# A change to a kernel

A Trainium2 kernel in raw Bass. Each change is traced through the code before it is run; then its result is given, and at the end why.

## The inputs

From the reference program:

~~~python
D_MODEL = 1024
BATCH = 1
SEQ = 256
DEPTH = 2
CONV_CH = D_MODEL // 2
CONV_WIDTH = 31
NSA_HEADS = 8
NSA_KV_HEADS = 2
HEAD_DIM = (D_MODEL // 2) // NSA_HEADS
CMP_BLOCK = 32
CMP_STRIDE = 16
CMP_HIDDEN = 256
SEL_BLOCK = 64
SEL_TOP_N = 16
WINDOW = 512
Q_BLOCK = 128
FORCE_SCORE = 1e4
SHORT_CONV_WIDTH = 3
MEM_LEN = 256
XA_HEADS = 4
XA_HEAD_DIM = D_MODEL // XA_HEADS
N_GROUPS = 4
EXPERTS_PER_GROUP = 8
N_EXPERTS = N_GROUPS * EXPERTS_PER_GROUP
EXPERT_HIDDEN = D_MODEL // 2
EXPERT_TOP_K = 2
DISPATCH_ROWS = 256
DN_ALPHA = (2 * DEPTH) ** 0.25
DN_BETA = (8 * DEPTH) ** -0.25
LN_EPS = 1e-5
NEG_INF = -1e30
KV_COLS = NSA_KV_HEADS * HEAD_DIM
EVEN_SPLIT_SIZES = (CONV_CH, CONV_CH, NSA_HEADS * HEAD_DIM, KV_COLS, KV_COLS, KV_COLS, KV_COLS, KV_COLS, KV_COLS, 3 * NSA_HEADS)
EVEN_IN_COLS = sum(EVEN_SPLIT_SIZES)
kernel_name = 'hybrid_conformer_nsa_shortconv_hmoe'
~~~

The reference program's inputs, by name, type and shape:

~~~text
x: float32 [1, 256, 1024]
mem: float32 [1, 256, 1024]
mem_wk: float32 [1024, 1024]
mem_wv: float32 [1024, 1024]
ev_w_in: float32 [1, 1024, 2328]
ev_conv_w: float32 [1, 31, 512]
ev_conv_b: float32 [1, 512]
ev_cnorm_g: float32 [1, 512]
ev_cnorm_b: float32 [1, 512]
ev_cmp_pe_k: float32 [1, 32, 64]
ev_cmp_w1_k: float32 [1, 2048, 256]
ev_cmp_w2_k: float32 [1, 256, 64]
ev_cmp_pe_v: float32 [1, 32, 64]
ev_cmp_w1_v: float32 [1, 2048, 256]
ev_cmp_w2_v: float32 [1, 256, 64]
ev_w_out: float32 [1, 1024, 1024]
od_w_in: float32 [1, 1024, 3072]
od_conv_w: float32 [1, 3, 1024]
od_w_out: float32 [1, 1024, 1024]
ln_mix_g: float32 [2, 1024]
ln_mix_b: float32 [2, 1024]
xa_wq: float32 [2, 1024, 1024]
xa_wo: float32 [2, 1024, 1024]
ln_xa_g: float32 [2, 1024]
ln_xa_b: float32 [2, 1024]
moe_wg: float32 [2, 1024, 4]
moe_bg: float32 [2, 4]
moe_we: float32 [2, 1024, 4, 8]
moe_be: float32 [2, 4, 8]
moe_w1: float32 [2, 32, 1024, 512]
moe_w3: float32 [2, 32, 1024, 512]
moe_w2: float32 [2, 32, 512, 1024]
ln_ffn_g: float32 [2, 1024]
ln_ffn_b: float32 [2, 1024]
~~~

## The kernel

This version passes the check below. Parts that the changes do not touch are left out, as marked.

~~~python
import math
from contextlib import ExitStack
import concourse.bass as bass
from concourse import mybir
F32 = mybir.dt.float32
BF16 = mybir.dt.bfloat16
U32 = mybir.dt.uint32
I32 = mybir.dt.int32
ACT = mybir.ActivationFunctionType
ALU = mybir.AluOpType
AX = mybir.AxisListType.X
P = 128
D = 1024
S = 256
TT = S // P
KC = D // P
DEPTH = 2
# ... lines 18 to 26 left out
NG = 4
EPG = 8
NE = NG * EPG
CAP = 32
Q = 4
# ... lines 32 to 39 left out
ALPHA = (2 * DEPTH) ** 0.25
# ... lines 41 to 46 left out
class Steps:
    def __init__(self, eng, sem):
        self.eng, self.sem, self.n = eng, sem, 0
    def mark(self, ins):
        ins.then_inc(self.sem, 1)
        self.n += 1
        return self.n
    def wait(self, n=None):
        self.eng.wait_ge(self.sem, self.n if n is None else n)
    def do(self, ins):
        self.mark(ins)
        self.wait()
def program(nc, T, out):
    ctx = ExitStack()
    with ctx:
        def sb(name, shape, dt=F32):
            return ctx.enter_context(nc.sbuf_tensor(name, shape, dt))
        def sem(name):
            return ctx.enter_context(nc.semaphore(name))
# ... lines 66 to 80 left out
        xT = sb("xT", [P, KC, S])
# ... lines 82 to 98 left out
        scr = sb("scr", [P, 2, S])
# ... lines 100 to 102 left out
        ones = sb("ones", [P, P])
# ... lines 104 to 110 left out
        half = sb("half", [P, TT])
        iota = sb("iota", [P, S + 1])
        eps = sb("eps", [P, 1])
        round_caps = sb("round_caps", [P, ROUNDS])
        u = sb("u", [P, S])
        rows1, rows2 = u[:, 0:P], u[0:C_ALL, P:2 * P]
        cw = sb("cw", [P, TAPS * CC])
        cols = sb("cols", [P, C_ALL])
# ... lines 119 to 124 stand in the diff
        topi = sb("topi", [P, TT, 2, 8], U32)
        topf = sb("topf", [P, TT, 2, 8])
        other = sb("other", [P, TT, NG])
        e01 = sb("e01", [P, TT, 2, NE])
        rs = sb("rs", [P, 8, TT])
        mask = sb("mask", [P, TT, NE])
        place = sb("place", [P, TT, NE])
        gate = sb("gate", [P, TT, NE])
        beyond = sb("beyond", [NE, ROUNDS])
        units_of = sb("units_of", [NE, 1])
        units = sb("units", [1, DEPTH, 2, NE + 1], I32)
        def carve(t, shapes):
            flat = t[:].rearrange({3: "p a b -> p (a b)", 4: "p a b c -> p (a b c)", 5: "p a b c d -> p (a b c d)"}[len(t.shape)])
            at, found = 0, []
            for names, sizes in shapes:
# ... lines 140 to 142 left out
                v_ = flat[:, at:at + n]
# ... lines 144 to 148 left out
        xgT, hid, hidT, th, glu, y, comb, disp, dispg = carve(xT, [
# ... lines 150 to 156 left out
        bn = sb("bn", [P, TT, Q, 6])
        mv = sb("mv", [P, TT, 2])
        rstd = sb("rstd", [P, TT, 1])
# ... lines 160 to 162 left out
        banks = [ctx.enter_context(nc.psum_tensor(f"bank{i}", [P, 512], F32)) for i in range(8)]
# ... lines 164 to 174 left out
        small_loaded = sem("small_loaded")
        bias_loaded = sem("bias_loaded")
# ... lines 177 to 203 left out
        ln_rstd = sem("ln_rstd")
        n_ready = sem("n_ready")
# ... lines 206 to 210 left out
        x_ready = [sem(f"x_ready{t}") for t in range(TT)]
        xT_by_dve = sem("xT_by_dve")
        xT_by_act = sem("xT_by_act")
        gexp_in = sem("gexp_in")
        gexp = sem("gexp")
        eexp_in = sem("eexp_in")
# ... lines 217 to 222 stand in the diff
        units_ready = sem("units_ready")
        class Family:
            def __init__(self, name):
                self.hid_done = sem(f"{name}_hid_done")
                self.tanh_done = sem(f"{name}_tanh_done")
# ... lines 228 to 239 left out
        families = [Family(f"moe{L}") for L in range(DEPTH)]
        slot_of, slot_uses, slot_last = {}, [0] * SLOTS, [None] * SLOTS
        order = []
        bank_of, fills, rotation = {}, [0] * 8, [0]
# ... lines 244 to 246 left out
        def slot(key):
            return slot_ap(slot_of[key][0])
        def wait_loaded(eng, key):
            s, n = slot_of[key]
            eng.wait_ge(loaded[s], 16 * n)
        def claim(pe, key, bank=None):
            b = rotation[0] if bank is None else bank
            if bank is None:
                rotation[0] = (b + 1) % 8
            if fills[b]:
                pe.wait_ge(bank_drained[b], fills[b])
            fills[b] += 1
            bank_of[key] = (b, fills[b])
            return banks[b]
        def filled(ins, key):
            ins.then_inc(bank_filled[bank_of[key][0]], 1)
        def wait_filled(eng, key):
            b, n = bank_of[key]
            eng.wait_ge(bank_filled[b], n)
            return banks[b]
        def drained(ins, key):
            ins.then_inc(bank_drained[bank_of[key][0]], 1)
        def wait_drained(eng, key):
            b, n = bank_of[key]
            eng.wait_ge(bank_drained[b], n)
# ... lines 272 to 278 left out
        def _(sp):
# ... lines 280 to 331 left out
            for L in range(DEPTH):
# ... lines 333 to 380 left out
                for e in range((TURNS - 2) * SETS, NE - SETS):
                    next_expert(e, e % SETS)
                for e in range(NE - SETS, NE):
# ... lines 384 to 387 left out
                at[0] = slots[(NE - SETS) % SETS][0]
            for t in range(TT):
                for done, h in enumerate((1, 0)):
                    hh = slice(512 * h, 512 * (h + 1))
# ... lines 392 to 395 left out
        def _(pe):
            mm = nc.tensor.matmul
            used = [0]
            def release(ins, key):
                assert order[used[0]] == key, (order[used[0]], key)
                used[0] += 1
                ins.then_inc(weights_used, 1)
            def keep_warm(ps, n):
# ... lines 404 to 415 stand in the diff
                    if h == 0:
                        keep_warm(ps, warm)
                        if key[0] == "n":
                            normal(key[1], t)
                    if key[0] == "x":
                        pe.wait_ge(x_loaded[t], 16)
                    for k in range(4):
                        cols_ = src[:, t, :].rearrange("p (q k) -> p k q", k=KC)[:, 4 * h + k, :]
                        ins = nc.tensor.transpose(ps[:, k * P:(k + 1) * P], cols_, ident[:, :])
                    filled(ins, (key, t, h))
            def transposed(key, src):
                for t in range(TT):
                    turned(key, src, t)
            AS_TURNED = [k for c in range(4) for k in (4 + c, c)]
# ... lines 430 to 436 stand in the diff
                for t in range(TT):
                    for h in range(2):
                        wait_drained(pe, (key, t, h))
            def by_weight(fresh, wkey, c0, rhs, ps, last):
                w = slot(wkey)[:, 0:KC * last].rearrange("p (k n) -> p k n", k=KC)
                for k in AS_TURNED:
                    if fresh is not None:
                        for t in range(TT):
# ... lines 445 to 451 stand in the diff
                    ws.append(slot(f"{name}{'ab'[h]}").rearrange("p (k n) -> p k n", k=KC))
                for t in range(TT):
                    for h in range(2):
                        ps = claim(pe, ("f", i, t, h))
                        for k in range(KC):
                            ins = mm(ps[:, :], oT[:, k, t * P:(t + 1) * P], ws[h][:, k, :], start=(k == 0), stop=(k == KC - 1))
# ... lines 458 to 463 stand in the diff
            def signal_release(key, tile):
                b, n = bank_of[tile]
                pe.wait_ge(bank_filled[b], n)
                release(pe.nop(), key)
            pe.wait_ge(zero_ready, 1)
# ... lines 469 to 471 left out
            for c in range(CC):
                ps = claim(pe, ("a", c))
                if c == 0:
                    keep_warm(ps, 4)
# ... lines 476 to 478 left out
                by_weight(None, "av", c * P, xT, ps[:, 0:S], 512)
            wait_loaded(pe, "ag")
            for c in range(CC):
                filled(by_weight(None, "ag", c * P, xT, banks[bank_of[("a", c)][0]][:, S:2 * S], 512), ("a", c))
# ... lines 483 to 485 left out
            ps = claim(pe, ("cols",))
            nc.tensor.transpose(ps[:, 0:TAPS * CC], rows1[0:TAPS * CC, :], ident[0:TAPS * CC, 0:TAPS * CC])
            filled(nc.tensor.transpose(ps[:, 128:128 + C_ALL], rows2[0:C_ALL, :], ident[0:C_ALL, 0:C_ALL]), ("cols",))
# ... lines 489 to 624 left out
            pe.wait_ge(small_loaded, 16 * 12)
# ... lines 626 to 641 left out
            for r in range(2):
                ps = claim(pe, ("sc", r))
                rr = slice(r * HD, (r + 1) * HD)
                for t in range(TT):
                    for c in range(CC):
                        ins = mm(ps[:, (t * CC + c) * 16:(t * CC + c) * 16 + NCMP], qT[rr, c, t * P:(t + 1) * P],
                                 k_cmpT[rr, c // 2, 0:NCMP], start=True, stop=True)
                filled(ins, ("sc", r))
# ... lines 650 to 654 left out
            signal_release("mv1", ("mv", 1, 1))
# ... lines 656 to 660 left out
                    scores(c + 1)
                if c > 0:
                    weigh(c - 1)
                attend(c)
            weigh(CC - 1)
            rotation[0] = 0
# ... lines 667 to 672 stand in the diff
                        for part in "chb":
                            wait_loaded(pe, f"od_{part}{h}")
                        for c in range(4):
                            ps = claim(pe, ("odc", 4 * h + c))
                            by_weight(2 if h == 0 and c == 0 else None, f"od_c{h}", c * P, xT, ps[:, 0:S], 512)
                            filled(by_weight(None, f"od_h{h}", c * P, xT, ps[:, S:2 * S], 512), ("odc", 4 * h + c))
                            ps = claim(pe, ("odb", 4 * h + c))
                            filled(by_weight(None, f"od_b{h}", c * P, xT, ps[:, 0:S], 512), ("odb", 4 * h + c))
                        signal_release(f"od_c{h}", ("odb", 4 * h + 3))
                        release(pe.nop(), f"od_h{h}")
# ... lines 683 to 689 stand in the diff
                    if j % 2 == 0:
                        wait_loaded(pe, wkey)
                    ps = claim(pe, ("xq", L, j))
                    for c in range(2):
                        ins = by_weight(3 * L if j + c == 0 else None, wkey, ((2 * j + c) % 4) * P, xT, ps[:, c * S:(c + 1) * S], 512)
                    filled(ins, ("xq", L, j))
                    if j % 2:
                        signal_release(wkey, ("xq", L, j))
                def xscores(h):
                    wait_drained(pe, ("xq", L, h))
                    ps = claim(pe, ("xs", L, h))
                    for t in range(TT):
                        for c in range(2):
                            ins = mm(ps[:, t * S:(t + 1) * S], qxT[:, 2 * h + c, t * P:(t + 1) * P],
                                     mem_kT[:, 2 * h + c, :], start=(c == 0), stop=(c == 1))
                    filled(ins, ("xs", L, h))
                def xattend(h):
                    pe.wait_ge(prob_ready, 2 * CC + L * XH + h + 1)
                    ps = claim(pe, ("xp", L, h))
# ... lines 709 to 712 left out
                    filled(ins, ("xp", L, h))
                def xweigh(h):
                    wait_drained(pe, ("xp", L, h))
                    ps = claim(pe, ("xo", L, h))
                    for c in range(2):
                        for m in range(2):
                            ins = mm(ps[:, c * S:(c + 1) * S], mem_v[:, m, (2 * h + c) * P:(2 * h + c + 1) * P],
                                     probT[:, h % 2, 0, m, :], start=(m == 0), stop=(m == 1))
                    filled(ins, ("xo", L, h))
                xqueries(0)
                xqueries(1)
                if L == 0:
                    for j in range(4):
                        wait_drained(pe, ("mk", j))
                        wait_drained(pe, ("mv", j % 2, j // 2))
# ... lines 728 to 740 left out
                xweigh(1)
                xattend(3)
                xweigh(2)
                xweigh(3)
                for h in range(XH):
# ... lines 746 to 761 stand in the diff
                    mm(acc[q][:, t * n:(t + 1) * n], residual[:, :], x[:, t, q * n:(q + 1) * n],
                       start=False, stop=False, skip_group_check=True)
                for q in range(Q):
                    mm(acc[q][:, :], zero16[:, 0:P], zero16[:, :], start=True, stop=False, skip_group_check=True)
                pe.wait_ge(x_ready[0], 3 * L + 2)
# ... lines 767 to 769 left out
                ps = claim(pe, ("pos", L))
                pe.wait_ge(bank_drained[7], fills[7])
                pe.wait_ge(mask_ready, TT * (L + 1))
                mm(ps[:, 0:NE], tri[:, :], mask[:, 0, :], start=True, stop=True)
                mm(ps[:, NE:2 * NE], tri[:, :], mask[:, 1, :], start=True, stop=False)
                filled(mm(ps[:, NE:2 * NE], ones[:, :], mask[:, 0, :], start=False, stop=True), ("pos", L))
                bX, b1, _, bY = banks[4:8]
                for t in range(TT):
                    ins = mm(bY[0:NE, 0:ROUNDS], mask[:, t, :], ones[:, 0:ROUNDS], start=(t == 0), stop=(t == TT - 1))
                ins.then_inc(counted, 1)
                pe.wait_ge(x_ready[1], 3 * L + 2)
# ... lines 781 to 785 left out
                qs = [slice(q * CAP, (q + 1) * CAP) for q in range(Q)]
# ... lines 787 to 825 left out
                mm(bY[0:1, 64 + NE:64 + 2 * NE], units_of[:, :], tri[0:NE, 0:NE], start=True, stop=True).then_inc(first_ready, 1)
# ... lines 827 to 874 left out
                for q in range(Q):
                    filled(mm(acc[q][:, 0:8], zero16[:, 0:P], zero16[:, 0:8], start=False, stop=True, skip_group_check=True),
                           ("f", 3 * L + 2, q))
                if L + 1 < DEPTH:
                    turned(("n", 3 * L + 2), x, 0, 14)
                    turned(("n", 3 * L + 2), x, 1, 4)
        def gain(st, v, i, t):
            v.wait_ge(gb_loaded, 32 * (i + 1))
            for h in range(2):
                wait_filled(v, (("n", i), t, h))
            return st.mark(nc.vector.tensor_tensor(x[:, t, :], x[:, t, :], gb[:, 0, :], ALU.mult))
        def gain_bias(st, v, i, t, multiplied=None):
            st.wait(gain(st, v, i, t) if multiplied is None else multiplied)
            nc.vector.tensor_tensor(x[:, t, :], x[:, t, :], gb[:, 1, :], ALU.add).then_inc(x_ready[t], 1)
        def row_rstd(v, i, t, groups):
            nc.vector.bn_aggr(out=mv[:, t, :], in_=bn[:, t, 0:groups, :].rearrange("p a b -> p (a b)")).then_inc(ln_stats, 1)
        def to_xT(st, v, i, t):
            ps = wait_filled(v, (("n", i), t, 1))
            for k in range(4, KC):
                ins = nc.vector.tensor_scalar(xT[:, k, t * P:(t + 1) * P], ps[:, (k - 4) * P:(k - 3) * P],
                                              lngT[:, i, 0, k:k + 1], lngT[:, i, 1, k:k + 1], ALU.mult, ALU.add)
# ... lines 896 to 938 stand in the diff
            return 2 * Q if i == LAST else Q + Q // 2
        def moe_norm_dve(st, v, i):
            L, n = i // 3, D // Q
            def stats(t, qs):
                for q in qs:
                    ps = wait_filled(v, ("f", i, q))
                    nc.vector.bn_stats(out=bn[:, t, q, :], in_=ps[:, t * n:(t + 1) * n]).then_inc(bank_stats, 1)
            def moments(t):
                v.wait_ge(bank_stats, 2 * Q * L + Q * (t + 1))
                row_rstd(v, i, t, Q)
            def shifts(t):
                v.wait_ge(ln_rstd, 2 * i + t + 1)
                nc.vector.scalar_tensor_tensor(out=shift[:, t, :], in0=mv[:, t, 0:1], scalar=-1.0, in1=rstd[:, t, :],
                                               op0=ALU.mult, op1=ALU.mult).then_inc(row_scale[t], 1)
            stats(0, range(Q))
            moments(0)
            stats(1, MOE_ORDER[:2])
            shifts(0)
            stats(1, MOE_ORDER[2:])
            moments(1)
            if i < LAST:
# ... lines 960 to 962 left out
                for q in range(2):
                    ps = banks[bank_of[("f", i, q)][0]]
                    ins = nc.vector.tensor_scalar(x[:, 1, q * n:(q + 1) * n], ps[:, n:2 * n], mv[:, 1, 0:1], rstd[:, 1, :], ALU.subtract, ALU.mult)
                    ins.then_inc(dve_plain, 1)
                    v.wait_ge(dve_plain, Q // 2 * L + q + 1)
                    v.sem_inc(bank_drained[bank_of[("f", i, q)][0]], 1)
# ... lines 969 to 972 left out
            else:
                v.wait_ge(gb_loaded, 32 * (i + 1))
                for t in range(TT):
                    for done, h in enumerate((1, 0)):
                        hh = slice(512 * h, 512 * (h + 1))
                        v.wait_ge(act_plain[t], (Q, Q // 2)[t] * L + 2 * (done + 1))
                        st.do(nc.vector.tensor_tensor(x[:, t, hh], x[:, t, hh], gb[:, 0, hh], ALU.mult))
                        nc.vector.tensor_tensor(x[:, t, hh], x[:, t, hh], gb[:, 1, hh], ALU.add).then_inc(out_ready, 1)
                        if t + done == 0:
                            shifts(1)
        def moe_norm_act(a, i):
            L, n = i // 3, D // Q
            for t in range(TT):
                a.wait_ge(row_scale[t], L + 1)
                for done, q in enumerate(MOE_ORDER):
                    if t == 1 and i < LAST and q < 2:
                        continue
# ... lines 990 to 992 left out
                    ins = nc.scalar.activation(x[:, t, q * n:(q + 1) * n], ps[:, t * n:(t + 1) * n], ACT.Identity,
                                               scale=rstd[:, t, :], bias=shift[:, t, :])
                    ins.then_inc(act_plain[t], 1)
            if i < LAST:
                a.wait_ge(act_plain[1], Q // 2 * (L + 1))
                for q in (2, 3):
                    a.sem_inc(bank_drained[bank_of[("f", i, q)][0]], 1)
# ... lines 1000 to 1005 stand in the diff
                    if k < 3:
                        ins.then_inc(xT_by_act, 1)
                drained(ins, (("n", i), t, 0))
        @block.vector
        def _(v):
            st = Steps(v, dve_step)
            tt, ts, stt, cp = nc.vector.tensor_tensor, nc.vector.tensor_scalar, nc.vector.scalar_tensor_tensor, nc.vector.tensor_copy
# ... lines 1013 to 1015 left out
            nc.vector.memset(g8[:, :, :], NEG)
            st.do(nc.vector.memset(pc[:, :, :, :], 0.0))
            zeros_set = st.n
            for t in range(TT):
                for h in range(2):
                    if h:
                        ps = wait_filled(v, (("x",), t, h))
                        drained(cp(xT[:, 4 * h:4 * h + 4, t * P:(t + 1) * P], ps[:, :].rearrange("p (k s) -> p k s", k=4)), (("x",), t, h))
            for c in range(CC):
                v.wait_ge(sig_ready, c + 1)
                ps = banks[bank_of[("a", c)][0]]
                drained(stt(out=aT[:, c, PAD:PAD + S], in0=scr[:, c % 2, :], scalar=1.0, in1=ps[:, 0:S], op0=ALU.add, op1=ALU.mult), ("a", c))
            ps = wait_filled(v, ("cols",))
            ts(cw[:, 0:TAPS * CC], ps[:, 0:TAPS * CC], 0.5, None, ALU.mult)
            drained(cp(cols[:, :], ps[:, P:P + C_ALL]), ("cols",))
            wait_drained(v, ("cols",))
            for t in range(TT):
                ps = wait_filled(v, (("mem",), t, 1))
                drained(cp(memT[:, 4:8, t * P:(t + 1) * P], ps[:, :].rearrange("p (k s) -> p k s", k=4)), (("mem",), t, 1))
# ... lines 1035 to 1044 left out
            for k in range(TAPS):
                for c in range(CC):
# ... lines 1047 to 1051 left out
                    st.wait(base + (k - 1) * CC + c + 1)
# ... lines 1053 to 1067 left out
            drained(ins, ("cmean",))
            wait_drained(v, ("cmean",))
            for c in range(CC):
                tt(aT[:, c, PAD:PAD + S], oT[:, c, :], oT[:, c, :], ALU.mult).then_inc(sq_ready, 1)
# ... lines 1072 to 1075 left out
            st.wait()
            for c in range(CC):
                ts(oT[:, c, :], oT[:, c, :], cols[:, C_CG + c:C_CG + c + 1], cols[:, C_CN + c:C_CN + c + 1],
                   ALU.mult, ALU.add).then_inc(convn_ready, 1)
# ... lines 1080 to 1082 left out
            st.wait()
            for c in range(CC):
                ts(oT[:, c, :], oT[:, c, :], 0.5, None, ALU.mult).then_inc(a_out, 1)
# ... lines 1086 to 1091 left out
            drained(tt(gt, gt, hh, ALU.mult), ("ch",))
            v.wait_ge(gelu_tanh, 1)
            stt(out=hh, in0=gt, scalar=1.0, in1=hh, op0=ALU.add, op1=ALU.mult).then_inc(gelu_out, 1)
# ... lines 1095 to 1097 left out
            st.wait(zeros_set)
            v.wait_ge(consts_ready, 2)
            gv = gates[:, :, :].rearrange("p t (h b) -> p t h b", b=3)
            for r in range(2):
# ... lines 1102 to 1108 left out
                drained(ins, ("sc", r))
# ... lines 1110 to 1130 left out
            def soft_in(c):
                o = 32 + 16 * (c % 2)
                ps = wait_filled(v, ("s", c, 0))
                nc.vector.tensor_reduce(stat[:, o:o + 4], ps[:, :].rearrange("p (n k) -> p n k", n=4), AX, ALU.max, negate=True).then_inc(neg_max, 1)
                for r in range(2):
                    ps = wait_filled(v, ("s", c, 1 + r))
                    nc.vector.tensor_reduce(stat[:, o + 8 + 2 * r:o + 10 + 2 * r], ps[:, :].rearrange("p (b k) -> p b k", b=2),
                                            AX, ALU.max, negate=True).then_inc(neg_max, 1)
            def soft_out(c, t):
# ... lines 1140 to 1149 left out
                st.do(tt(s2, s2, gv[:, t, 2 * c:2 * c + 2, 1:3], ALU.mult))
                pv = weights[c % 2][:, :, t, 0:2 * n].rearrange("p r (b k) -> p r b k", b=2)
                tt(pv, pv, s2.unsqueeze(3).to_broadcast([P, 2, 2, n]), ALU.mult).then_inc(prob_ready, 1)
            def evac_pU(c):
                ps = wait_filled(v, ("pT", c, 2))
                drained(cp(probT[:, 0, :, :, P:S], ps[:, :].rearrange("p (b k q) -> p b k q", b=2, k=2)), ("pT", c, 2))
            soft_in(0)
            for c in range(CC):
                soft_out(c, 0)
                soft_out(c, 1)
# ... lines 1160 to 1165 stand in the diff
                    for c in range(KC):
                        pch = wait_filled(v, ("odc", c))
                        v.wait_ge(od_c, c + 1)
                        ub = aT[:, c % 2, PAD - 2:PAD + S]
                        st.do(tt(aT[:, c % 2, PAD:PAD + S], scr[:, c % 2, :], pch[:, S:2 * S], ALU.mult))
                        w = [cols[:, C_OD + 8 * k + c:C_OD + 8 * k + c + 1] for k in range(3)]
                        drained(ts(u[:, :], ub[:, 2:2 + S], w[2], None, ALU.mult), ("odc", c))
                        wait_drained(v, ("odc", c))
                        for k in (1, 0):
# ... lines 1175 to 1181 stand in the diff
                    nc.vector.tensor_reduce(stat[:, o:o + 2], ps[:, :].rearrange("p (t k) -> p t k", t=2), AX, ALU.max, negate=True).then_inc(neg_max, 1)
                def x_out(h):
                    o = 32 + 8 * (h % 2)
                    wait_drained(v, ("xs", L, h))
                    s2 = stat[:, o + 2:o + 4]
                    st.do(nc.vector.reciprocal(s2, s2))
                    pv = prob[:, h % 2, :, 0:S]
                    tt(pv, pv, s2.unsqueeze(2).to_broadcast([P, 2, S]), ALU.mult).then_inc(prob_ready, 1)
                x_in(0)
                for h in range(XH):
                    x_out(h)
                    if h + 1 < XH:
                        x_in(h + 1)
                    ps = wait_filled(v, ("xp", L, h))
# ... lines 1196 to 1213 stand in the diff
                    st.do(nc.vector.max(top[:, t, 1, :], every))
                    st.do(nc.vector.max_index(topi[:, t, 1, :], top[:, t, 1, :], every))
                def two_experts(t):
                    st.do(cp(topf[:, t, 1, 0:2], topi[:, t, 1, 0:2]))
# ... lines 1218 to 1234 stand in the diff
                def column(t_, e):
                    return t_[:, :, bass.ds(e, 1)] if not isinstance(e, int) else t_[:, :, e:e + 1]
                def build(e, r):
                    at_ = slice(1, 1 + CAP) if isinstance(r, int) else bass.ds(r * CAP + 1, CAP)
                    tt(disp, iota[:, at_].unsqueeze(1).to_broadcast([P, TT, CAP]),
                       column(place, e).to_broadcast([P, TT, CAP]), ALU.is_equal).then_inc(fam.disp_built, 1)
                def weight(e):
                    tt(dispg, disp.unsqueeze(2).to_broadcast([P, TT, Q, CAP]),
                       column(gate, e).unsqueeze(3).to_broadcast([P, TT, Q, CAP]), ALU.mult).then_inc(fam.disp_gated, 1)
                def take(fam, xg):
                    nc.vector.transpose(xg, banks[4][:, 0:S].rearrange("p (q k) -> p k q", k=KC)).then_inc(fam.gathered, 1)
                def silu_in(fam):
                    stt(out=glu, in0=th, scalar=1.0, in1=banks[5][0:P // 2, 0:S], op0=ALU.add, op1=ALU.mult).then_inc(fam.glu_done, 1)
                def glu_out(fam):
                    for a in range(2):
                        ins = stt(out=hid[a * 64:(a + 1) * 64, :], in0=glu[:, a * P:(a + 1) * P], scalar=0.5,
                                  in1=banks[5][P // 2:P, a * P:(a + 1) * P], op0=ALU.mult, op1=ALU.mult)
# ... lines 1252 to 1264 left out
                drained(stt(out=place[:, :, :], in0=pv, scalar=1.0, in1=mask[:, :, :], op0=ALU.add, op1=ALU.mult), ("pos", L))
# ... lines 1266 to 1269 left out
                nc.vector.tensor_reduce(units_of[:, :], beyond[:, :], AX, ALU.add).then_inc(units_of_ready, 1)
# ... lines 1271 to 1276 left out
                cp(units[0:1, L, :, 0:NE], banks[7][0:1, 64:64 + 2 * NE].rearrange("p (f e) -> p f e", f=2)).then_inc(units_ready, 1)
# ... lines 1278 to 1285 left out
                st.wait()
# ... lines 1287 to 1308 left out
                v.sem_inc(fam.disp_built, 1)
# ... lines 1310 to 1313 left out
        def _(a):
            st = Steps(a, act_step)
            act, cp = nc.scalar.activation, nc.scalar.copy
            for t in range(TT):
                ps = wait_filled(a, (("x",), t, 0))
                drained(cp(xT[:, 0:4, t * P:(t + 1) * P], ps[:, :].rearrange("p (k s) -> p k s", k=4)), (("x",), t, 0))
            for c in range(CC):
# ... lines 1321 to 1323 left out
                act(scr[:, c % 2, :], ps[:, S:2 * S], ACT.Tanh, scale=0.5).then_inc(sig_ready, 1)
            for t in range(TT):
                ps = wait_filled(a, (("mem",), t, 0))
                drained(cp(memT[:, 0:4, t * P:(t + 1) * P], ps[:, :].rearrange("p (k s) -> p k s", k=4)), (("mem",), t, 0))
# ... lines 1328 to 1330 left out
            for j in range(2):
                ps = wait_filled(a, ("q", j))
                drained(nc.scalar.mul(qT[:, 2 * j:2 * j + 2, :], ps[:, :].rearrange("p (c s) -> p c s", c=2), HD ** -0.5), ("q", j))
# ... lines 1334 to 1341 left out
            a.sem_inc(bank_drained[bank_of[("z",)][0]], 1)
# ... lines 1343 to 1345 left out
            drained(ins, ("k",))
            for t in range(TT):
# ... lines 1348 to 1350 left out
                drained(ins, ("v", t))
            for j in range(4):
                ps = wait_filled(a, ("mk", j))
                drained(nc.scalar.mul(mem_kT[:, 2 * j:2 * j + 2, :], ps[:, :].rearrange("p (c s) -> p c s", c=2), (D // XH) ** -0.5), ("mk", j))
            ps = wait_filled(a, ("cvar",))
            drained(act(scr[:, 0, :], ps[:, 0:S], ACT.Sqrt, bias=eps[:, :]), ("cvar",))
# ... lines 1357 to 1361 left out
            def exps(c):
# ... lines 1363 to 1377 left out
                drained(ins, ("s", c, 0))
                for r in range(2):
# ... lines 1380 to 1385 left out
                    drained(ins, ("s", c, 1 + r))
            def evac_pT(c):
                for r in range(2):
                    ps = wait_filled(a, ("pT", c, r))
                    st.mark(cp(probT[:, r, :, 0, 0:P], ps[:, 0:2 * P].rearrange("p (b q) -> p b q", b=2)))
                    drained(cp(pcT[:, r, :], ps[0:16, 2 * P:4 * P]), ("pT", c, r))
                ps = wait_filled(a, ("pT", c, 3))
                drained(cp(probT[:, 1, :, :, P:S], ps[:, :].rearrange("p (b k q) -> p b k q", b=2, k=2)), ("pT", c, 3))
            def evac_mv(t, h):
                ps = wait_filled(a, ("mv", t, h))
                drained(cp(mem_v[:, t, h * 512:(h + 1) * 512], ps[:, :]), ("mv", t, h))
            evac_mv(0, 0)
            ps = wait_filled(a, ("chT",))
            drained(cp(ghidT[:, :, :], ps[:, 0:P].rearrange("p (c n) -> p c n", c=2)), ("chT",))
# ... lines 1400 to 1402 left out
            drained(nc.scalar.mul(v_cmp[0:NCMP, :, :], ps[0:NCMP, 64:64 + 2 * HD].rearrange("p (g n) -> p g n", g=2), 0.5), ("c2",))
# ... lines 1404 to 1408 left out
            for c in range(CC):
                if c + 1 < CC:
                    exps(c + 1)
                if c > 0:
                    ps = wait_filled(a, ("o", c - 1))
                    drained(cp(oT[:, CC + c - 1, :], ps[:, 0:S]), ("o", c - 1))
                evac_pT(c)
            ps = wait_filled(a, ("o", CC - 1))
            drained(cp(oT[:, 2 * CC - 1, :], ps[:, 0:S]), ("o", CC - 1))
            for L in range(DEPTH):
                if L == 1:
                    for c in range(KC):
# ... lines 1421 to 1423 left out
                        cp(scr[:, c % 2, :], ps[:, 0:S]).then_inc(od_c, 1)
                if L == 0:
                    a.wait_ge(small_loaded, 16 * 12)
                norm_act(a, 3 * L)
                def evac_xq(j):
                    ps = wait_filled(a, ("xq", L, j))
                    drained(cp(qxT[:, 2 * j:2 * j + 2, :], ps[:, :].rearrange("p (c s) -> p c s", c=2)), ("xq", L, j))
                def xexps(h):
# ... lines 1432 to 1437 left out
                    drained(act(prob[:, h % 2, 1, 0:S], ps[:, S:2 * S], ACT.Exp, bias=stat[:, o + 1:o + 2], accum_out=stat[:, o + 3:o + 4]), ("xs", L, h))
                def evac_xo(h):
                    ps = wait_filled(a, ("xo", L, h))
                    drained(cp(oT[:, 2 * h:2 * h + 2, :], ps[:, :].rearrange("p (c s) -> p c s", c=2)), ("xo", L, h))
# ... lines 1442 to 1461 left out
                def first_half(fam, n1):
                    a.wait_ge(fam.hid_done, n1)
                    act(th, banks[5][0:P // 2, 0:S], ACT.Tanh, scale=0.5).then_inc(fam.tanh_done, 1)
                def second_half(fam, n1, cb, yy):
                    a.wait_ge(fam.comb_done, n1)
                    cp(cb, banks[7][:, S:2 * S]).then_inc(fam.comb_ready, 1)
                    a.wait_ge(fam.y_done, n1)
                    cp(yy, banks[7][:, 0:D // Q]).then_inc(fam.y_ready, 1)
# ... lines 1470 to 1486 left out
        def _(g):
# ... lines 1488 to 1495 left out
            def small(dst, src):
                g.dma_start(dst, src).then_inc(small_loaded, 16)
# ... lines 1498 to 1502 left out
            for m in range(2):
                for s, n in enumerate(("ln_mix", "ln_xa", "ln_ffn")):
                    dst = lngT[:, :, m, :].rearrange("p (l s) k -> p s l k", s=3)[:, s, :, :]
                    g.dma_start(dst, T[f"{n}_{'gb'[m]}"].rearrange("l (p k) -> p l k", k=KC)).then_inc(small_loaded, 16)
            g.dma_start(rbias[:, :, 0:NG], T["moe_bg"].unsqueeze(0).to_broadcast([P, DEPTH, NG])).then_inc(bias_loaded, 16)
            g.dma_start(rbias[:, :, NG:NG + NE], T["moe_be"].rearrange("l g e -> l (g e)").unsqueeze(0).to_broadcast([P, DEPTH, NE])).then_inc(bias_loaded, 16)
# ... lines 1509 to 1525 left out
            def load_gb(i):
                n = ("ln_mix", "ln_xa", "ln_ffn")[i % 3]
                for m in range(2):
                    g.dma_start(gb[:, m, :], T[f"{n}_{'gb'[m]}"][i // 3:i // 3 + 1, :].to_broadcast([P, D])).then_inc(gb_loaded, 16)
            def norm(i):
                for t in range(TT):
                    g.wait_ge(ln_stats, 2 * i + t + 1)
                    st.do(nc.gpsimd.tensor_scalar(vare[:, t, :], mv[:, t, 1:2], EPS, None, ALU.add))
                    nc.gpsimd.tensor_tensor(rstd[:, t, :], vare[:, t, :], half[:, t:t + 1], ALU.pow).then_inc(ln_rstd, 1)
# ... lines 1535 to 1546 left out
            for i in range(LN_COUNT):
# ... lines 1548 to 1550 left out
                if i + 1 < LN_COUNT:
                    for t in range(TT):
                        g.wait_ge(x_ready[t], i + 1)
# ... lines 1554 to 1571 left out
~~~

## The check

Each version is built for the chip and then run in the instruction-level simulator with its race detector on. The run must end, and the outputs must be finite and agree with the reference within bounds. A version can fail by a data race, a semaphore race, a deadlock, NaN or inf, wrong values, a read of memory that it has not written, or a refusal by the build. The simulator fills memory that was never written with NaN and refuses most reads of bytes that still belong to an earlier tile.

## Change 1, to the kernel above

~~~diff
--- before.py
+++ after.py
@@ -119,6 +119,7 @@
         lngT = sb("lngT", [P, LN_COUNT, 2, KC])
         wr = sb("wr", [P, DEPTH, KC, NG + NE])
         rbias = sb("rbias", [P, DEPTH, NG + NE])
+        wr_sum = sb("wr_sum", [P, DEPTH, NG + NE])
         lg = sb("lg", [P, TT, NG, EPG])
         g8 = sb("g8", [P, TT, 8])
         top = sb("top", [P, TT, 2, 8])
@@ -217,6 +218,7 @@
         eexp = sem("eexp")
         mask_ready = sem("mask_ready")
         xa_done = sem("xa_done")
+        wr_folded = sem("wr_folded")
         counted = sem("counted")
         units_of_ready = sem("units_of_ready")
         first_ready = sem("first_ready")
@@ -404,12 +406,15 @@
                 for _ in range(n):
                     mm(ps[:, :], zero16[:, 0:P], zero16[:, :], start=True, stop=True)
             def normal(i, t):
-                if i % 3 == 2:
+                if i % 3 == 1:
+                    for h in range(2):
+                        wait_drained(pe, ("f", i, t, h))
+                elif i % 3 == 2:
                     pe.wait_ge(act_plain[t], sum((Q, Q // 2)[t] for j in range(2, i + 1, 3)))
                     if t == 1:
                         pe.wait_ge(dve_plain, Q // 2 * (i // 3 + 1))
                 else:
-                    pe.wait_ge(n_ready, 2 * (2 * (i // 3) + i % 3) + t + 1)
+                    pe.wait_ge(n_ready, 4 * (i // 3) + t + 1)
             def turned(key, src, t, warm=0):
                 for h in range(2):
                     ps = claim(pe, (key, t, h))
@@ -430,7 +435,7 @@
             def fresh_part(i, k, t):
                 c, h = k % 4, k // 4
                 if c < 3:
-                    pe.wait_ge((xT_by_act, xT_by_dve)[h], 3 * (TT * i + t) + c + 1)
+                    pe.wait_ge((xT_by_act, xT_by_dve)[h], 3 * (TT * (i - (i + 1) // 3) + t) + c + 1)
                 else:
                     wait_drained(pe, (("n", i), t, h))
             def wait_xT(key):
@@ -445,7 +450,7 @@
                             fresh_part(fresh, k, t)
                     ins = mm(ps, w[:, k, c0:c0 + P], rhs[:, k, :], start=(k == 4), stop=(k == 3))
                 return ins
-            def out_projection(name, i):
+            def out_projection(name, i, between=None):
                 ws = []
                 for h in range(2):
                     wait_loaded(pe, f"{name}{'ab'[h]}")
@@ -458,6 +463,8 @@
                         filled(ins, ("f", i, t, h))
                         if t == 1 and h == 0:
                             turned(("n", i), x, 0)
+                            if between is not None:
+                                between()
                     if t == 1:
                         signal_release(f"{name}a", ("f", i, 1, 0))
                         signal_release(f"{name}b", ("f", i, 1, 1))
@@ -667,6 +674,11 @@
             pe.wait_ge(a_out, CC)
             for c in range(CC):
                 wait_drained(pe, ("o", c))
+            def fold_router():
+                ps = claim(pe, ("fold",))
+                pe.wait_ge(wr_folded, 1)
+                n = 2 * DEPTH * (NG + NE)
+                filled(mm(ps[:, 0:n], ones[:, :], scr[:, :, :].rearrange("p a s -> p (a s)")[:, S:S + n], start=True, stop=True), ("fold",))
             for L in range(DEPTH):
                 if L == 1:
                     for h in range(2):
@@ -683,7 +695,7 @@
                         release(pe.nop(), f"od_b{h}")
                     for c in range(KC):
                         wait_drained(pe, ("odb", c))
-                out_projection(f"wo_mix{L}", 3 * L)
+                out_projection(f"wo_mix{L}", 3 * L, fold_router if L == 0 else None)
                 turned(("n", 3 * L), x, 1, 10)
                 def xqueries(j):
                     wkey = f"xq{L}{j // 2}"
@@ -746,16 +758,23 @@
                     wait_drained(pe, ("xo", L, h))
                 pe.nop().then_inc(xa_done, 1)
                 out_projection(f"xo{L}", 3 * L + 1)
-                def logits(t, warm=0):
-                    ps = claim(pe, ("lg", L, t))
-                    keep_warm(ps, warm)
-                    for k in AS_TURNED:
-                        fresh_part(3 * L + 1, k, t)
-                        ins = mm(ps[:, 0:NG + NE], xT[:, k, t * P:(t + 1) * P], wr[:, L, k, :], start=(k == 4), stop=(k == 3))
-                    filled(ins, ("lg", L, t))
-                logits(0)
-                turned(("n", 3 * L + 1), x, 1, 7)
-                logits(1, 6)
+                def logits(t, part):
+                    if part == 0:
+                        claim(pe, ("lg", L, t))
+                        for h in range(2):
+                            wait_drained(pe, (("n", 3 * L + 1), t, h))
+                    ps = banks[bank_of[("lg", L, t)][0]]
+                    for k in range(4 * part, 4 * part + 4):
+                        ins = mm(ps[:, 0:NG + NE], xT[:, k, t * P:(t + 1) * P], wr[:, L, k, :], start=(k == 0), stop=(k == KC - 1))
+                    if part == 1:
+                        filled(ins, ("lg", L, t))
+                if L == 0:
+                    wait_drained(pe, ("fold",))
+                logits(0, 0)
+                turned(("n", 3 * L + 1), x, 1)
+                logits(0, 1)
+                logits(1, 0)
+                logits(1, 1)
                 acc = [claim(pe, ("f", 3 * L + 2, q), bank=q) for q in range(Q)]
                 def start_sum(q, t):
                     n = D // Q
@@ -896,43 +915,43 @@
                 if k < KC - 1:
                     ins.then_inc(xT_by_dve, 1)
             drained(ins, (("n", i), t, 1))
-        def norm_dve(st, v, i, between=None, behind=None):
+        def norm_stats(st, v, i, t, h):
+            if i and h == 0:
+                v.wait_ge(x_ready[t], i)
+            key = ("f", i, t, h)
+            ps = wait_filled(v, key)
+            xx = x[:, t, h * 512:(h + 1) * 512]
+            drained(nc.vector.scalar_tensor_tensor(out=xx, in0=xx, scalar=ALPHA, in1=ps[:, :], op0=ALU.mult, op1=ALU.add), key)
+            wait_drained(v, key)
+            st.mark(nc.vector.bn_stats(out=bn[:, t, h, :], in_=xx))
+        def norm_dve(st, v, i, behind=None):
             if i == 0:
                 v.wait_ge(small_loaded, 16 * 12)
-            def stats(t, h):
-                if i and h == 0:
-                    v.wait_ge(x_ready[t], i)
-                key = ("f", i, t, h)
-                ps = wait_filled(v, key)
-                xx = x[:, t, h * 512:(h + 1) * 512]
-                drained(nc.vector.scalar_tensor_tensor(out=xx, in0=xx, scalar=ALPHA, in1=ps[:, :], op0=ALU.mult, op1=ALU.add), key)
-                wait_drained(v, key)
-                st.mark(nc.vector.bn_stats(out=bn[:, t, h, :], in_=xx))
             def plain(t):
                 st.wait()
                 row_rstd(v, i, t, 2)
                 v.wait_ge(ln_rstd, 2 * i + t + 1)
                 nc.vector.tensor_scalar(x[:, t, :], x[:, t, :], mv[:, t, 0:1], rstd[:, t, :], ALU.subtract, ALU.mult).then_inc(n_ready, 1)
-            stats(0, 0)
-            stats(0, 1)
+            norm_stats(st, v, i, 0, 0)
+            norm_stats(st, v, i, 0, 1)
             plain(0)
-            stats(1, 0)
+            norm_stats(st, v, i, 1, 0)
             to_xT(st, v, i, 0)
             gain_bias(st, v, i, 0)
-            stats(1, 1)
-            if between is None:
-                plain(1)
-                to_xT(st, v, i, 1)
-            else:
-                st.wait()
-                row_rstd(v, i, 1, 2)
-                between()
-                v.wait_ge(ln_rstd, 2 * i + 2)
-                nc.vector.tensor_scalar(x[:, 1, :], x[:, 1, :], mv[:, 1, 0:1], rstd[:, 1, :], ALU.subtract, ALU.mult).then_inc(n_ready, 1)
+            if behind is not None:
                 behind()
-                to_xT(st, v, i, 1)
-                return
+            norm_stats(st, v, i, 1, 1)
+            plain(1)
+            to_xT(st, v, i, 1)
             gain_bias(st, v, i, 1)
+        def raw_to_xT(v, i, t):
+            ps = wait_filled(v, (("n", i), t, 1))
+            drained(nc.vector.tensor_copy(xT[:, 4:KC, t * P:(t + 1) * P], ps[:, :].rearrange("p (k s) -> p k s", k=4)), (("n", i), t, 1))
+        def row_plain(st, v, i, t):
+            v.wait_ge(ln_rstd, 2 * i + t + 1)
+            for h in range(2):
+                wait_filled(v, (("n", i), t, h))
+            return st.mark(nc.vector.tensor_scalar(x[:, t, :], x[:, t, :], mv[:, t, 0:1], rstd[:, t, :], ALU.subtract, ALU.mult))
         MOE_ORDER = (2, 3, 0, 1)
         LAST = LN_COUNT - 1
         def moe_plain_by_act(i):
@@ -1000,6 +1019,9 @@
         def norm_act(a, i):
             for t in range(TT):
                 ps = wait_filled(a, (("n", i), t, 0))
+                if i % 3 == 1:
+                    drained(nc.scalar.copy(xT[:, 0:4, t * P:(t + 1) * P], ps[:, :].rearrange("p (k s) -> p k s", k=4)), (("n", i), t, 0))
+                    continue
                 for k in range(4):
                     ins = nc.scalar.activation(xT[:, k, t * P:(t + 1) * P], ps[:, k * P:(k + 1) * P], ACT.Identity,
                                                scale=lngT[:, i, 0, k:k + 1], bias=lngT[:, i, 1, k:k + 1])
@@ -1160,6 +1182,34 @@
                 if c + 1 < CC:
                     soft_in(c + 1)
                 evac_pU(c)
+            NR = NG + NE
+            def fold_router():
+                v.wait_ge(small_loaded, 16 * 12)
+                flat = scr[:, :, :].rearrange("p a s -> p (a s)")
+                for L in range(DEPTH):
+                    for m in (1, 0):
+                        w = wr[:, L, :, :] if m == 0 else flat[:, 0:KC * NR // 2].rearrange("p (k n) -> p k n", n=NR)
+                        sums = flat[:, S + (2 * L + m) * NR:S + (2 * L + m + 1) * NR]
+                        for half in range(2):
+                            ks = slice(4 * half, 4 * half + 4)
+                            dst = w[:, ks, :] if m == 0 else w
+                            st.do(tt(dst, wr[:, L, ks, :], lngT[:, 3 * L + 1, m, ks].unsqueeze(2).to_broadcast([P, 4, NR]), ALU.mult))
+                            if m == 1:
+                                part = sums if half == 0 else e01[:, :, :, :].rearrange("p t m e -> p (t m e)")[:, 0:NR]
+                                st.do(nc.vector.tensor_reduce(part, w.rearrange("p k n -> p n k"), AX, ALU.add))
+                                if half == 1:
+                                    st.do(tt(sums, sums, part, ALU.add))
+                            elif half == 1:
+                                st.do(nc.vector.tensor_reduce(sums, w.rearrange("p k n -> p n k"), AX, ALU.add))
+                st.wait()
+                v.sem_inc(wr_folded, 1)
+            def take_fold():
+                ps = wait_filled(v, ("fold",))
+                v.wait_ge(bias_loaded, 32)
+                for L in range(DEPTH):
+                    ts(wr_sum[:, L, :], ps[:, 2 * L * NR:(2 * L + 1) * NR], -1.0, None, ALU.mult)
+                    ins = tt(rbias[:, L, :], rbias[:, L, :], ps[:, (2 * L + 1) * NR:(2 * L + 2) * NR], ALU.add)
+                drained(ins, ("fold",))
             for L in range(DEPTH):
                 if L == 1:
                     st.do(nc.vector.memset(aT[:, 0:2, PAD - 2:PAD], 0.0))
@@ -1175,7 +1225,9 @@
                             st.do(stt(out=u[:, :], in0=ub[:, k:k + S], scalar=w[k], in1=u[:, :], op0=ALU.mult, op1=ALU.add))
                         ps = wait_filled(v, ("odb", c))
                         drained(tt(oT[:, c, :], u[:, :], ps[:, 0:S], ALU.mult), ("odb", c))
-                norm_dve(st, v, 3 * L)
+                if L == 0:
+                    fold_router()
+                norm_dve(st, v, 3 * L, take_fold if L == 0 else None)
                 def x_in(h):
                     ps = wait_filled(v, ("xs", L, h))
                     o = 32 + 8 * (h % 2)
@@ -1196,18 +1248,25 @@
                     drained(cp(probT[:, h % 2, 0, :, :], ps[:, :].rearrange("p (m s) -> p m s", m=2)), ("xp", L, h))
                 fam = families[L]
                 def group_logits(t):
-                    if t == 0:
-                        v.wait_ge(bias_loaded, 32)
+                    i = 3 * L + 1
+                    v.wait_ge(ln_rstd, 2 * i + t + 1)
                     ps = wait_filled(v, ("lg", L, t))
-                    st.do(tt(g8[:, t, 0:NG], ps[:, 0:NG], rbias[:, L, 0:NG], ALU.add))
-                    drained(tt(lg[:, t, :, :], ps[:, NG:NG + NE].rearrange("p (g e) -> p g e", g=NG),
-                               rbias[:, L, NG:NG + NE].rearrange("p (g e) -> p g e", g=NG), ALU.add), ("lg", L, t))
+                    every = lg[:, t, :, :].rearrange("p g e -> p (g e)")
+                    groups = g8[:, t, 0:NG]
+                    for dst, c0, c1 in ((groups, 0, NG), (every, NG, NG + NE)):
+                        ins = stt(out=dst, in0=wr_sum[:, L, c0:c1], scalar=mv[:, t, 0:1], in1=ps[:, c0:c1], op0=ALU.mult, op1=ALU.add)
+                        if c0 == 0:
+                            st.mark(ins)
+                    drained(ins, ("lg", L, t))
+                    st.wait()
+                    st.do(stt(out=groups, in0=groups, scalar=rstd[:, t, :], in1=rbias[:, L, 0:NG], op0=ALU.mult, op1=ALU.add))
                     st.do(nc.vector.max(top[:, t, 0, :], g8[:, t, :]))
-                    st.do(nc.vector.max_index(topi[:, t, 0, :], top[:, t, 0, :], g8[:, t, :]))
+                    st.mark(nc.vector.max_index(topi[:, t, 0, :], top[:, t, 0, :], g8[:, t, :]))
+                    wait_drained(v, ("lg", L, t))
+                    st.do(stt(out=every, in0=every, scalar=rstd[:, t, :], in1=rbias[:, L, NG:NG + NE], op0=ALU.mult, op1=ALU.add))
                 def one_group(t):
                     st.do(cp(topf[:, t, 0, 0:1], topi[:, t, 0, 0:1]))
                     st.do(ts(other[:, t, :], iota[:, 0:NG], topf[:, t, 0, 0:1], NEG, ALU.not_equal, ALU.mult))
-                    wait_drained(v, ("lg", L, t))
                     st.do(tt(lg[:, t, :, :], lg[:, t, :, :], other[:, t, :].unsqueeze(2).to_broadcast([P, NG, EPG]), ALU.add))
                 def two_best(t):
                     every = lg[:, t, :, :].rearrange("p g e -> p (g e)")
@@ -1218,17 +1277,29 @@
                     st.do(tt(e01[:, t, :, :], iota[:, 0:NE].unsqueeze(1).to_broadcast([P, 2, NE]),
                              topf[:, t, 1, 0:2].unsqueeze(2).to_broadcast([P, 2, NE]), ALU.is_equal))
                     tt(mask[:, t, :], e01[:, t, 0, :], e01[:, t, 1, :], ALU.add).then_inc(mask_ready, 1)
-                def first_tile():
-                    one_group(0)
-                    two_best(0)
-                norm_dve(st, v, 3 * L + 1, lambda: group_logits(0), first_tile)
-                two_experts(0)
-                multiplied = gain(st, v, 3 * L + 1, 1)
-                group_logits(1)
-                one_group(1)
-                two_best(1)
-                two_experts(1)
-                gain_bias(st, v, 3 * L + 1, 1, multiplied)
+                def route(t):
+                    group_logits(t)
+                    one_group(t)
+                    two_best(t)
+                    two_experts(t)
+                i = 3 * L + 1
+                norm_stats(st, v, i, 0, 0)
+                norm_stats(st, v, i, 0, 1)
+                st.wait()
+                row_rstd(v, i, 0, 2)
+                norm_stats(st, v, i, 1, 0)
+                raw_to_xT(v, i, 0)
+                st.wait(row_plain(st, v, i, 0))
+                gain_bias(st, v, i, 0)
+                norm_stats(st, v, i, 1, 1)
+                st.wait()
+                row_rstd(v, i, 1, 2)
+                raw_to_xT(v, i, 1)
+                plain_made = row_plain(st, v, i, 1)
+                route(0)
+                route(1)
+                st.wait(plain_made)
+                gain_bias(st, v, i, 1)
                 def exponents():
                     ts(rs[:, 0, :], top[:, :, 0, 0], -1.0, None, ALU.mult).then_inc(gexp_in, 1)
                     tt(rs[:, 2, :], top[:, :, 1, 1], top[:, :, 1, 0], ALU.subtract).then_inc(eexp_in, 1)
~~~

### Trace

1. The diff, hunk by hunk.
   - Adds `wr_sum` [P, 2, 36] F32 (288 bytes per partition) and the semaphore `wr_folded`.
   - `normal`: for `i % 3 == 1` it waits on the drains of `("f", i, t, h)`; the last branch now waits `n_ready` at `4 * (i // 3) + t + 1`.
   - `fresh_part`: new count on `xT_by_act` / `xT_by_dve`.
   - `out_projection`: a `between` hook after `turned(("n", i), x, 0)`.
   - PE `fold_router`: one matmul of `ones` by `scr`, tile `("fold",)`; passed for L = 0 only.
   - `logits(t, part)`: in two halves, waits for n tiles drained and, at L = 0, for `("fold",)` drained.
   - DVE: `norm_stats`, `norm_dve` (without its `between` branch), `raw_to_xT`, `row_plain`.
   - ACT `norm_act`: a plain copy into xT when `i % 3 == 1`.
   - DVE `fold_router` (writes `scr`, `e01`, `wr`) and `take_fold` (writes `wr_sum`, `rbias`).
   - `group_logits`, `one_group`, `route`, and the explicit sequence for norm 3L+1.

2. Does the folded arithmetic stay inside `scr`? Flattened, `scr` has 512 columns. The scratch `flat[:, 0:KC * NR // 2]` is 8·36/2 = 144 columns, viewed as [4, 36]. Sums sit at `S + (2 * L + m) * NR`: 256, 292, 328, 364, the last ending at 400. The PE reads `[:, S:S + n]` with n = 144, also 256 to 400. The order `for m in (1, 0)` uses `wr` for the bias sum before the gain overwrites it. `e01` holds 128 columns and receives 36 as `part`, which the reduction writes before it is read. Every step is an `st.do`, and `v.sem_inc(wr_folded, 1)` follows, so the PE's read is ordered by `pe.wait_ge(wr_folded, 1)`. The load of `wr` is issued in left-out lines; DVE waits `small_loaded` at 16·12, the one visible small-load wait that the PE also makes.

3. Are `wr_sum` and `rbias` ready for `group_logits`? `take_fold` waits `bias_loaded` 32 and its last `tt` carries `drained(ins, ("fold",))`. PE runs `wait_drained(pe, ("fold",))` before `logits(0, 0)`, and DVE waits for `("lg", L, t)` filled before reading them. That chain orders the reads. Each `take_fold` instruction takes at most one tensor from PSUM, which the Trainium skill's PSUM page requires of VectorE.

4. Banks at L = 0: `rotation[0] = 0`. f00, f01, f10 take 0, 1, 2; n t0 takes 3, 4; fold 5; f11 6; n t1 7 and 0. Rotation is then 1 rather than 0. The 16 claims of the cross attention (xq, xs, xp, xo, four each) leave it at 1. For i = 1: f 1, 2, 3; n t0 4, 5; f11 6; lg0 7; n t1 0, 1; lg1 2. The `acc` claims on banks 0 to 3 wait for those drains, which ACT and DVE make without needing `acc`. The `("pos", L)` claim follows left-out lines that may set the rotation. In the passing version the printed claims leave rotation 2 there, a bank `acc[2]` holds, so those lines must set it. The shift alone shows no fault.

5. Is x overwritten while the PE still transposes it for i = 1? `row_plain` does `wait_filled(v, (("n", i), t, h))` for both h, then writes x. The PE starts its transposes only after `wait_drained(pe, ("f", i, t, h))`, which marks the residual write done. Both directions are closed. `logits(0, 0)` waits for both n t0 drains before it reads xT, and `logits(1, 0)` does so for t1.

6. `fresh_part` counts: xT_by_act and xT_by_dve are no longer incremented for i = 1 and 4. `i - (i + 1) // 3` gives 0 for i = 0, 1 for i = 2, 2 for i = 3, 3 for i = 5: exactly the number of earlier norms that still increment. Correct.

7. `n_ready`: does its new formula match the producers? Before, both norms 3L and 3L+1 passed through `norm_dve`, each adding two. The old wait `2 * (2 * (i // 3) + i % 3) + t + 1` was therefore 1, 2 for i = 0; 3, 4 for i = 1; 5, 6 for i = 3. Four increments a layer accounted for it fully, and the MoE norm waits on `act_plain` and `dve_plain` instead.
   - After the change, `plain(t)` in `norm_dve` keeps `.then_inc(n_ready, 1)`. It is called for i = 3L only: two per layer.
   - The removed `between` branch took its own `.then_inc(n_ready, 1)` with it. The norm 3L+1 now uses `row_plain`, which returns `st.mark(...)`; that increments `dve_step`, not `n_ready`.
   - The wait is now `pe.wait_ge(n_ready, 4 * (i // 3) + t + 1)`. For i = 0: 1 and 2, met by the two `plain` calls. For i = 3: 5 and 6.

8. Could another increment supply the missing two? The old count was exact against the printed increments, and the left-out lines are unchanged. An extra one there would have let the old waits pass early, and two extras per layer would have broken the passing order of x writes and transposes. So at L = 1 the semaphore stands at 2 before norm 3.

9. Following L = 1, i = 3:
   - PE runs `out_projection("wo_mix1", 3)`, fills f(3,0,0), f(3,0,1), f(3,1,0), then `turned(("n", 3), x, 0)` calls `normal(3, 0)`, waiting for `n_ready` ≥ 5.
   - DVE runs `norm_stats` for both halves of tile 0, then `plain(0)`: `n_ready` becomes 3. It runs `norm_stats(st, v, 3, 1, 0)`, whose f tile is filled already.
   - DVE enters `to_xT(st, v, 3, 0)`, whose `wait_filled(v, (("n", 3), 0, 1))` needs the PE's transposes.
   - PE needs 5, and DVE could reach only 4, by `plain(1)`, which lies beyond this wait. Even 4 is short of 5. Neither moves again.

10. Does anything fail in layer 0 first? There `normal(0, t)` is met, and `route(0)`, `route(1)` read `mv` and `rstd` after `v.wait_ge(ln_rstd, 2 * i + t + 1)`. `g8` columns 0 to 3 are marked and waited before the in-place `stt`; `lg` is covered by `wait_drained(v, ("lg", L, t))`. The final gain waits `plain_made`. No printed line shows an earlier race, and the new operands are ordinary SBUF or single-PSUM forms.

11. Weighing: the riskiest new memory accesses, the scr scratch and the in-place `wr` scaling, close by `wr_folded`. The count of `n_ready` does not close: two increments per layer against a stride of four. It is certain on every schedule, at the mixer norm of layer 1. The forecast is a hang with the PE waiting for `n_ready` 5 while it holds 3.

Verdict before the run: it deadlocks (chance of passing: 3 in 100).

### Result

The version deadlocked.

~~~text
DeadlockException: Deadlock detected!
simulate(): machine quiescent with 59 timeline(s) still parked — deadlock:
  core 0 I-2771: parked on SemWait { wait: SyncWait { sync_type: semaphore, id: 165, ant_name: Some("n_ready"), wait_mode: sem_ge_imm, wait_value: Some(5), wait_reg: None }, receive_overhead_ns: 29 }
  core 0 I-4690: parked on SemWait { wait: SyncWait { sync_type: semaphore, id: 115, ant_name: Some("bank_filled4"), wait_mode: sem_ge_imm, wait_value: Some(17), wait_reg: None }, receive_overhead_ns: 7 }
~~~

## Trying a fix

Steps 7 to 9 name this fault. The message's `n_ready` wait for 5 is `normal(3, 0)`; only `plain` still increments it, twice per layer. The stride of 4 must become 2. An extra increment in `row_plain` would signal something that no printed wait needs.

~~~diff
--- before.py
+++ after.py
@@ -415,5 +415,5 @@
                         pe.wait_ge(dve_plain, Q // 2 * (i // 3 + 1))
                 else:
-                    pe.wait_ge(n_ready, 4 * (i // 3) + t + 1)
+                    pe.wait_ge(n_ready, 2 * (i // 3) + t + 1)
             def turned(key, src, t, warm=0):
                 for h in range(2):
~~~

With stride 2 the waits are 1 and 2 for `i = 0`, then 3 and 4 for `i = 3`, each equal to the count after the matching `plain(t)`, so no transpose starts early. The patch adds no memory and no claim. What remains is a fault behind the hang: the second layer's bank order, left-out lines that use changed counts, or values bent by scaling the logits after the matmul. The printed orderings close, so a pass is likely. Chance of passing: 85 in 100.

The patched version passed the check.

The run confirms that waits of 3 and 4 in layer 1 are met, and that the rest of the change passes with them; the patched version was not run on a chip. The patch cures the fault and gives up no overlap and no part of the change. The transposes still wait for the write of `x` by `plain(t)`. Adding an increment of `n_ready` to `row_plain`, with the stride of 4 kept, would be another way to mend it; that version was not run.

## Why change 1 failed

A wait for at least a count is met only if the remaining increments can reach that count. The rule comes from the code's own counts. Before the change both norms 3L and 3L+1 ran through `norm_dve` and added two each, so the old stride of four matched its producers. The Trainium skill's page on hangs lists unsatisfiable semaphore waits as a cause, so a chip would be expected to stall too (not run).

The trace in hindsight. The forecast was right. Step 7 decided it, by setting two increments a layer against a stride of four, and step 9 followed it to the stall; both hold.

Step 8 rested on left-out lines when it excluded another increment; the deadlock bears it out. Step 4 inferred that left-out lines set the rotation before `("pos", L)`, which no message shows directly. The patched version differs from the failing one only in the `n_ready` wait, so the points that steps 2 to 6 and 10 examined raised no failure in the simulator; for a chip that settles nothing. The trace named no second fault, and none showed once the wait was mended.

To carry over. When a change moves some iterations off a code path that increments a shared semaphore, recount the increments per layer from every remaining producer and compare them with the stride in each wait, at the second layer as well as the first.
